# Shorter start-up and tail: order of initial memsets and loads, and the last block of the ScalarE stream peeled out of its loop

A Trainium2 kernel in raw Bass, reviewed for correctness before it was run.

## The reference

~~~python
import math
import jax, jax.numpy as jnp
from jax import lax
import numpy as np
D_MODEL = 1024
BATCH = 1
SEQ = 2048
DEPTH = 2
CHUNK = 64
N_A_LAYERS = DEPTH // 2
N_B_LAYERS = DEPTH - N_A_LAYERS
RET_HEADS = 4
RET_QK_DIM = D_MODEL // RET_HEADS
RET_V_DIM = 2 * RET_QK_DIM
RET_WIDTH = RET_HEADS * RET_V_DIM
SWA_HEADS = 16
SWA_KV_HEADS = 2
SWA_GROUP = SWA_HEADS // SWA_KV_HEADS
SWA_HEAD_DIM = 64
SWA_WIDTH = SWA_HEADS * SWA_HEAD_DIM
WINDOW = 128
WINDOW_CHUNKS = WINDOW // CHUNK
ROPE_THETA = 10000.0
EPS = 1e-6
NEG_INF = -1e30
kernel_name = "yoco_retention_swa_sink_hybrid"
def rmsnorm(x, g):
    xf = x.astype(jnp.float32)
    y = xf * lax.rsqrt(jnp.mean(xf * xf, axis=-1, keepdims=True) + EPS)
    return (y * g.astype(jnp.float32)).astype(x.dtype)
def rope_tables(seq, dim):
    inv = 1.0 / (ROPE_THETA ** (jnp.arange(0, dim, 2, dtype=jnp.float32) / dim))
    ang = jnp.arange(seq, dtype=jnp.float32)[:, None] * inv[None, :]
    return jnp.cos(ang), jnp.sin(ang)
def apply_rope(x, cos, sin):
    xf = x.astype(jnp.float32)
    x1, x2 = jnp.split(xf, 2, axis=-1)
    c = cos[:, None, :]
    s = sin[:, None, :]
    return jnp.concatenate([x1 * c - x2 * s, x2 * c + x1 * s], axis=-1).astype(x.dtype)
def retention_layer(h, w_in, w_out):
    B, S, _ = h.shape
    NC = S // CHUNK
    proj = h @ w_in
    q, k, v, g = jnp.split(proj, [D_MODEL, 2 * D_MODEL, 2 * D_MODEL + RET_WIDTH], axis=-1)
    cos, sin = rope_tables(S, RET_QK_DIM)
    q = apply_rope(q.reshape(B, S, RET_HEADS, RET_QK_DIM), cos, sin).astype(jnp.float32)
    k = apply_rope(k.reshape(B, S, RET_HEADS, RET_QK_DIM), cos, sin).astype(jnp.float32)
    k = k * (RET_QK_DIM ** -0.5)
    v = v.reshape(B, S, RET_HEADS, RET_V_DIM).astype(jnp.float32)
    log_gamma = jnp.log(1.0 - 2.0 ** (-5.0 - jnp.arange(RET_HEADS, dtype=jnp.float32)))
    idx = jnp.arange(CHUNK, dtype=jnp.float32)
    rel = idx[:, None] - idx[None, :]
    decay_in = jnp.where(rel[None] >= 0, jnp.exp(log_gamma[:, None, None] * jnp.maximum(rel, 0.0)[None]), 0.0)
    xi = jnp.exp(log_gamma[:, None] * (idx[None, :] + 1.0))
    zeta = jnp.exp(log_gamma[:, None] * (CHUNK - 1.0 - idx[None, :]))
    g_chunk = jnp.exp(log_gamma * CHUNK)
    qc = q.reshape(B, NC, CHUNK, RET_HEADS, RET_QK_DIM).transpose(0, 1, 3, 2, 4)
    kc = k.reshape(B, NC, CHUNK, RET_HEADS, RET_QK_DIM).transpose(0, 1, 3, 2, 4)
    vc = v.reshape(B, NC, CHUNK, RET_HEADS, RET_V_DIM).transpose(0, 1, 3, 2, 4)
    sc = jnp.einsum('bnhid,bnhjd->bnhij', qc, kc) * decay_in[None, None]
    o_inner = jnp.einsum('bnhij,bnhje->bnhie', sc, vc)
    def step(R, inp):
        q_i, k_i, v_i = inp
        o = jnp.einsum('bhid,bhde->bhie', q_i, R) * xi[None, :, :, None]
        R_new = g_chunk[None, :, None, None] * R + jnp.einsum(
            'bhjd,bhje->bhde', k_i * zeta[None, :, :, None], v_i)
        return R_new, o
    R0 = jnp.zeros((B, RET_HEADS, RET_QK_DIM, RET_V_DIM), jnp.float32)
    xs = (qc.transpose(1, 0, 2, 3, 4), kc.transpose(1, 0, 2, 3, 4), vc.transpose(1, 0, 2, 3, 4))
    _, o_cross = lax.scan(step, R0, xs)
    o = o_inner + o_cross.transpose(1, 0, 2, 3, 4)
    o = o.transpose(0, 1, 3, 2, 4).reshape(B, S, RET_HEADS, RET_V_DIM)
    mu = jnp.mean(o, axis=-1, keepdims=True)
    var = jnp.mean(jnp.square(o - mu), axis=-1, keepdims=True)
    o = ((o - mu) * lax.rsqrt(var + EPS)).reshape(B, S, RET_WIDTH).astype(h.dtype)
    y = o * jax.nn.silu(g)
    return y @ w_out
def banded(t, NC):
    B = t.shape[0]
    tc = t.reshape(B, NC, CHUNK, SWA_KV_HEADS, SWA_HEAD_DIM)
    padded = jnp.pad(tc, ((0, 0), (WINDOW_CHUNKS - 1, 0), (0, 0), (0, 0), (0, 0)))
    parts = [padded[:, w:w + NC] for w in range(WINDOW_CHUNKS)]
    return jnp.concatenate(parts, axis=2)
def shared_kv(h, kv_norm, w_kv):
    B, S, _ = h.shape
    NC = S // CHUNK
    hn = rmsnorm(h, kv_norm)
    kv = hn @ w_kv
    k, v = jnp.split(kv, 2, axis=-1)
    cos, sin = rope_tables(S, SWA_HEAD_DIM)
    k = apply_rope(k.reshape(B, S, SWA_KV_HEADS, SWA_HEAD_DIM), cos, sin)
    v = v.reshape(B, S, SWA_KV_HEADS, SWA_HEAD_DIM)
    return banded(k, NC), banded(v, NC)
def swa_sink_layer(h, w_in, sinks, w_out, kb, vb):
    B, S, _ = h.shape
    NC = S // CHUNK
    proj = h @ w_in
    q, g = jnp.split(proj, 2, axis=-1)
    cos, sin = rope_tables(S, SWA_HEAD_DIM)
    q = apply_rope(q.reshape(B, S, SWA_HEADS, SWA_HEAD_DIM), cos, sin)
    qc = q.reshape(B, NC, CHUNK, SWA_KV_HEADS, SWA_GROUP, SWA_HEAD_DIM)
    s = jnp.einsum('bnqgrd,bnkgd->bngrqk', qc, kb).astype(jnp.float32) * (SWA_HEAD_DIM ** -0.5)
    slot = jnp.arange(WINDOW_CHUNKS * CHUNK)
    off = WINDOW_CHUNKS - 1 - slot // CHUNK
    valid = (jnp.arange(NC)[:, None] - off[None, :]) >= 0
    s = jnp.where(valid[None, :, None, None, None, :], s, NEG_INF)
    sink = sinks.astype(jnp.float32).reshape(SWA_KV_HEADS, SWA_GROUP)[None, None, :, :, None, None]
    m = jnp.maximum(jnp.max(s, axis=-1, keepdims=True), sink)
    p = jnp.exp(s - m)
    probs = p / (jnp.sum(p, axis=-1, keepdims=True) + jnp.exp(sink - m))
    o = jnp.einsum('bngrqk,bnkgd->bnqgrd', probs.astype(vb.dtype), vb)
    o = o.reshape(B, S, SWA_WIDTH)
    y = o * jax.nn.silu(g)
    return y @ w_out
def setup_inputs(seed: int = 0) -> dict:
    key = jax.random.key(seed)
    ks = jax.random.split(key, 12)
    f32 = jnp.float32
    x = jax.random.normal(ks[0], (BATCH, SEQ, D_MODEL), f32)
    ret_norm = 1.0 + 0.02 * jax.random.normal(ks[1], (N_A_LAYERS, D_MODEL), f32)
    ret_w_in = jax.random.normal(ks[2], (N_A_LAYERS, D_MODEL, 2 * D_MODEL + 2 * RET_WIDTH), f32) * D_MODEL ** -0.5
    ret_w_out = jax.random.normal(ks[3], (N_A_LAYERS, RET_WIDTH, D_MODEL), f32) * RET_WIDTH ** -0.5
    kv_norm = 1.0 + 0.02 * jax.random.normal(ks[4], (D_MODEL,), f32)
    w_kv = jax.random.normal(ks[5], (D_MODEL, 2 * SWA_KV_HEADS * SWA_HEAD_DIM), f32) * D_MODEL ** -0.5
    swa_norm = 1.0 + 0.02 * jax.random.normal(ks[6], (N_B_LAYERS, D_MODEL), f32)
    swa_w_in = jax.random.normal(ks[7], (N_B_LAYERS, D_MODEL, 2 * SWA_WIDTH), f32) * D_MODEL ** -0.5
    swa_sinks = 2.0 + jax.random.normal(ks[8], (N_B_LAYERS, SWA_HEADS), f32)
    swa_w_out = jax.random.normal(ks[9], (N_B_LAYERS, SWA_WIDTH, D_MODEL), f32) * SWA_WIDTH ** -0.5
    final_norm = 1.0 + 0.02 * jax.random.normal(ks[10], (D_MODEL,), f32)
    return {"x": x, "ret_norm": ret_norm, "ret_w_in": ret_w_in, "ret_w_out": ret_w_out,
            "kv_norm": kv_norm, "w_kv": w_kv, "swa_norm": swa_norm, "swa_w_in": swa_w_in,
            "swa_sinks": swa_sinks, "swa_w_out": swa_w_out, "final_norm": final_norm}
def reference(x, ret_norm, ret_w_in, ret_w_out, kv_norm, w_kv, swa_norm, swa_w_in,
              swa_sinks, swa_w_out, final_norm):
    h = x
    kb = None
    vb = None
    for layer in range(DEPTH):
        if layer < N_A_LAYERS:
            h = h + retention_layer(rmsnorm(h, ret_norm[layer]), ret_w_in[layer], ret_w_out[layer])
            if layer == N_A_LAYERS - 1:
                kb, vb = shared_kv(h, kv_norm, w_kv)
        else:
            j = layer - N_A_LAYERS
            h = h + swa_sink_layer(rmsnorm(h, swa_norm[j]), swa_w_in[j], swa_sinks[j],
                                   swa_w_out[j], kb, vb)
    return rmsnorm(h, final_norm)
_drawn_inputs = setup_inputs
def setup_inputs(seed=0):
    import zlib
    import numpy as np
    out = dict(_drawn_inputs(seed))
    spreads = {}
    factors = {'kv_norm': 8.0, 'swa_norm': 8.0, 'swa_sinks': 8.0, 'final_norm': 2.923}
    for name, (base, spread) in spreads.items():
        noise = np.random.default_rng([zlib.crc32(name.encode()), seed]).standard_normal(out[name].shape)
        drawn = base * np.exp(spread * noise) if base else spread * noise
        out[name] = __import__('jax').numpy.asarray(drawn.astype(out[name].dtype))
    for name, factor in factors.items():
        out[name] = (out[name] * factor).astype(out[name].dtype)
    return out
~~~

## The kernel before

This version passed the check below.

Parts that the change does not touch are left out, as marked.

~~~python
from contextlib import ExitStack
import numpy as np
import concourse.bass as bass
from concourse import mybir
F32 = mybir.dt.float32
F32R = mybir.dt.float32r
I32 = mybir.dt.int32
ALU = mybir.AluOpType
ACT = mybir.ActivationFunctionType
AX_X = mybir.AxisListType.X
P = 128
SEQ, D = 2048, 1024
BT = 512
BLOCKS = SEQ // BT
TT = BT // P
KT = D // P
HEADS, DK, DV = 4, 256, 512
RC = 256
SH, SKV, SD = 16, 2, 64
CH = 64
NCH = BT // CH
EPS = 1e-6
RSQRT_STEPS = 15
NEG = -1e30
CHUNK = 2048
HEAD_CHUNKS = 8
POST_CHUNKS = 14
KV, Q0, Q1, O0 = 0, 1, 5, 10
GATE_CHUNK = [3, 3, 4, 4, 7, 7, 8, 9]
HALF_CHUNKS = (8, 9)
class Count:
    def __init__(self, sem, head=0, post=0, unit=1, credit=0):
        self.sem, self.head, self.post = sem, head, post
        self.unit, self.credit = unit, credit
        self.total = HEADS * head + post
class Place:
    def __init__(self, section, b=0, h=None):
        self.section, self.b, self.h = section, b, h
    def __call__(self, c, n):
        if self.section == "start":
            return n * c.unit
        base = c.credit + n
        if self.section == "post":
            base += HEADS * c.head
        assert base > 0
        value = self.b * (c.total * c.unit) + base * c.unit
        if self.section == "head" and c.head:
            value = value + self.h * (c.head * c.unit)
        return value
def build(nc, x, x_t, stream, rope_a, rope_b, mask, ident, ret_cols, gains, sinks, fnorm, out):
    with ExitStack() as ctx:
        def sb(name, shape, dt=F32):
            return ctx.enter_context(nc.sbuf_tensor(name, shape, dt))
        def count(name, **kw):
            return Count(ctx.enter_context(nc.semaphore(name)), **kw)
        ps = ctx.enter_context(nc.psum_tensor("ps", [P, 8, 512], F32))
# ... lines 57 to 59 left out
        hres = sb("hres", [P, TT, D])
        xhi = sb("xhi", [P, KT, BT], F32R)
        xlo = sb("xlo", [P, KT, BT], F32R)
        state = sb("state", [P, HEADS * 2 * DV])
        kwin = sb("kwin", [P, SKV, 10, CH])
        vwin = sb("vwin", [P, 2, 2, TT, P], F32R)
        idt = sb("idt", [P, P])
        ones = sb("ones", [P, P])
        cosa = sb("cosa", [P, 2, BT])
        cosb = sb("cosb", [P, 2, TT * 32])
        tri = sb("tri", [P, 2 * RC])
        rcol = sb("rcol", [P, HEADS * 16])
        gain = sb("gain", [P, 3, KT])
        sink = sb("sink", [P, 2, 4])
        nprev = sb("nprev", [P, 1])
        mhalf = sb("mhalf", [P, 4])
        ssq = sb("ssq", [P, 4])
        rstd = sb("rstd", [P, 4])
# ... lines 78 to 96 left out
        rinv = sb("rinv", [P, 4])
        junk = sb("junk", [P, 16])
        fr = sb("fr", [P, 12288], F32R)
        qhl = [fr[:, i * 1024:(i + 1) * 1024].rearrange("p (d t) -> p d t", d=2) for i in range(2)]
# ... lines 101 to 129 left out
        consts = count("consts_loaded")
        inits = count("memory_initialised")
        w_loaded = [count(f"w_loaded{i}", head=4, post=7, unit=16) for i in range(2)]
        w_scaled = count("w_scaled", post=10)
        w_hi = count("w_hi", head=8, post=14)
        w_split = count("w_split", head=8, post=14, credit=2)
        w_used = count("w_used", head=8, post=14, credit=2)
        ropes_loaded = count("ropes_loaded", post=2, unit=16, credit=2)
        x_loaded = count("x_loaded", post=1, unit=16, credit=1)
        out_stored = count("out_stored", post=4, unit=16, credit=1)
        fn_loaded = count("fn_loaded", post=1, unit=16)
        xt_loaded = [count(f"xt_loaded{i}", post=1, unit=16, credit=1) for i in range(2)]
        sq_done = count("x_squares", post=8, credit=8)
        sq_added = count("x_squares_added", post=7, credit=7)
        ss_mm = count("x_square_sums", post=1, credit=1)
        xms_done = count("x_mean_squares", post=1, credit=1)
        xrstd_done = count("x_inverse_rms", post=1, credit=1)
        xdiag_done = count("x_inverse_rms_spread", post=1, credit=1)
        xrow_mm = count("x_inverse_rms_row", post=1, credit=1)
        xrow_done = count("x_inverse_rms_row_stored", post=1, credit=1)
        xn_done = count("x_normed", post=8, credit=8)
        x_hi = count("x_hi", post=16, credit=8)
        x_lo = count("x_lo", post=16, credit=8)
        sq_sum = count("sq_sum", post=8)
        rsqrt_step = count("rsqrt_step", post=2 * RSQRT_STEPS)
# ... lines 155 to 175 left out
        u_mm = count("state_update", head=2)
        a_new = count("state_new", head=2, credit=1)
        r_hi = count("r_hi", head=2)
        r_lo = count("r_lo", head=2)
        o_cross = count("o_cross_terms", head=1)
        o_mm = count("o_tile", head=4, credit=1)
        o_stat = count("o_stats", head=4)
        o_mv = count("o_mean_var", head=4)
# ... lines 184 to 195 left out
        out_mm = count("out_tile", head=6)
        h_add = count("h_added", head=8, credit=5)
        kv_mm = count("kv_tile", post=3)
        k_parts = count("k_rope_products", post=2)
# ... lines 200 to 216 left out
        qk_masked = count("qk_masked", post=2)
        mx_done = count("row_max", post=16)
        mxs_done = count("row_max_sink", post=16)
        nm_done = count("neg_max", post=16)
        sd_done = count("sink_shifted", post=16)
        e_done = count("exps", post=16)
        den_done = count("denominator", post=16)
        rinv_done = count("denominator_inverse", post=16)
        p_done = count("probabilities", post=16)
        p_tr = count("probabilities_transposed", post=16)
        pt_hi = count("pt_hi", post=16)
        pt_lo = count("pt_lo", post=16)
        pv = count("pv", post=16)
        y2 = count("pv_read", post=32)
        y2_gated = count("held_gated", post=4)
        y2_hi = count("y2_hi", post=8)
        y2_lo = count("y2_lo", post=8)
        o2_mm = count("window_out_tile", post=6)
        h2_add = count("h_added_window", post=8, credit=5)
        fin = count("final_normed", post=4)
        nprev_set = count("nprev_set", post=1, credit=1)
        credited = [w_split, w_used, out_stored, a_new, o_mm, h_add, h2_add, nprev_set]
        INITS, CONSTS = 7, 5
        passed = ctx.enter_context(nc.semaphore("waits_passed"))
        block = ctx.enter_context(nc.Block())
        def chunk_view(c, kt):
            return [w[c % 2][:, :].rearrange("p (k n) -> p k n", k=kt) for w in (whi, wlo)]
        @block.sync
        def _(sp):
            for dst, src in ((idt[:, :], ident), (tri[:, :], mask), (rcol[:, :], ret_cols),
                             (gain[:, :, :], gains), (sink[:, :, :], sinks)):
                sp.dma_start(dst, src).then_inc(consts.sem, 16)
            def load_chunk(at, c, src, width=CHUNK):
                sp.wait_ge(w_split.sem, at(w_split, c - 1))
                sp.dma_start(raw[c % 2][:, 0:width], src).then_inc(w_loaded[c % 2].sem, 16)
            sp.wait_ge(inits.sem, INITS)
            with sp.Fori(0, BLOCKS) as b:
                with sp.Fori(0, HEADS) as h:
                    at = Place("head", b, h)
                    for c in range(HEAD_CHUNKS):
                        load_chunk(at, c, stream[bass.ds(h * (HEAD_CHUNKS * P) + c * P, P), :])
                at = Place("post", b)
                for c in range(POST_CHUNKS):
                    row = HEADS * HEAD_CHUNKS + c - (c > HALF_CHUNKS[0])
                    src = stream[row * P:(row + 1) * P, :]
                    if c in HALF_CHUNKS:
                        half = c - HALF_CHUNKS[0]
                        load_chunk(at, c, src[:, half * CHUNK // 2:(half + 1) * CHUNK // 2], CHUNK // 2)
                    else:
                        load_chunk(at, c, src)
        @block.gpsimd
        def _(pool):
            pool.memset(state[:, :], 0.0).then_inc(inits.sem, 1)
            pool.memset(kwin[:, :, :, :], 0.0).then_inc(inits.sem, 1)
            pool.memset(vwin[:, :, :, :, :].bitcast(F32), 0.0).then_inc(inits.sem, 1)
            pool.memset(nprev[:, :], NEG).then_inc(inits.sem, 1)
            pool.memset(mhalf[:, :], -0.5).then_inc(inits.sem, 1)
            pool.memset(ones[:, :], 1.0).then_inc(inits.sem, 1)
            for n, c in enumerate(credited):
                pool.memset(junk[:, n:n + 1], 0.0).then_inc(c.sem, c.credit * c.unit)
            pool.memset(junk[:, len(credited):len(credited) + 1], 0.0).then_inc(inits.sem, 1)
            pool.wait_ge(inits.sem, INITS)
            pool.wait_ge(consts.sem, 16 * CONSTS)
            def split_chunk(at, c, width=CHUNK):
                pool.wait_ge(w_loaded[c % 2].sem, at(w_loaded[c % 2], c // 2 + 1))
                pool.wait_ge(w_used.sem, at(w_used, c - 1))
                pool.sem_inc(passed, 1)
                src = raw[c % 2][:, 0:width]
                hi, lo = whi[c % 2][:, 0:width], wlo[c % 2][:, 0:width]
                pool.tensor_scalar(hi, src, 1.0, 1.0, ALU.mult, ALU.mult).then_inc(w_hi.sem, 1)
                pool.wait_ge(w_hi.sem, at(w_hi, c + 1))
                pool.tensor_tensor(lo, src, hi.bitcast(F32), ALU.subtract).then_inc(w_split.sem, 1)
            def split_chunk_with_gain(at, c, norm, first_kt, kts, width=CHUNK):
                pool.wait_ge(w_loaded[c % 2].sem, at(w_loaded[c % 2], c // 2 + 1))
                pool.wait_ge(w_used.sem, at(w_used, c - 1))
                pool.sem_inc(passed, 1)
                src = raw[c % 2][:, 0:width]
                hi, lo = whi[c % 2][:, 0:width], wlo[c % 2][:, 0:width]
                tiles = src.rearrange("p (k n) -> p k n", k=kts)
                for k in range(kts):
                    ins = pool.tensor_scalar(tiles[:, k, :], tiles[:, k, :], gain[:, norm, first_kt + k:first_kt + k + 1], 1.0, ALU.mult, ALU.mult)
                ins.then_inc(w_scaled.sem, 1)
                pool.wait_ge(w_scaled.sem, at(w_scaled, c + 1))
                pool.sem_inc(passed, 1)
                pool.tensor_scalar(hi, src, 1.0, 1.0, ALU.mult, ALU.mult).then_inc(w_hi.sem, 1)
                pool.wait_ge(w_hi.sem, at(w_hi, c + 1))
                pool.tensor_tensor(lo, src, hi.bitcast(F32), ALU.subtract).then_inc(w_split.sem, 1)
            def x_root(at):
                pool.wait_ge(xms_done.sem, at(xms_done, 1))
                pool.tensor_tensor(xrstd[:, :], xms[:, :], mhalf[:, :], ALU.pow).then_inc(xrstd_done.sem, 1)
            x_root(Place("start"))
            with pool.Fori(0, BLOCKS) as b:
                with pool.Fori(0, HEADS) as h:
                    at = Place("head", b, h)
                    for c in range(HEAD_CHUNKS):
                        split_chunk(at, c)
                        if c == 5:
                            pool.wait_ge(o_var.sem, at(o_var, 1))
                            pool.tensor_tensor(ors[:, :], ov2[:, :], mhalf[:, :], ALU.pow).then_inc(o_rstd.sem, 1)
                at = Place("post", b)
                for c in range(POST_CHUNKS):
# ... lines 318 to 325 left out
        def _(pe):
            def three(dst, lhs, rhs, start, stop):
                pe.matmul(dst, lhs[0], rhs[0], start=start, stop=False)
                pe.matmul(dst, lhs[0], rhs[1], start=False, stop=False)
                return pe.matmul(dst, lhs[1], rhs[0], start=False, stop=stop)
            def over_tokens(t, bank, c, width, xs, first_kt, kts, start, stop):
                w = chunk_view(c, kts)
                for k in range(kts):
                    tok = slice(t * P, (t + 1) * P)
                    mm = three(ps[:, bank, 0:width], [v[:, first_kt + k, tok] for v in xs],
                               [v[:, k, 0:width] for v in w], start and k == 0, stop and k == kts - 1)
                return mm
            xs = [xhi, xlo]
            def next_square_sums(at):
                pe.wait_ge(sq_added.sem, at(sq_added, 7))
                for t in range(TT):
                    mm = pe.matmul(ps[:, 0, t:t + 1], sqacc[:, t * P:(t + 1) * P], ones[:, 0:1], start=True, stop=True)
                mm.then_inc(ss_mm.sem, 1)
            def next_rms_row(at):
                pe.wait_ge(xdiag_done.sem, at(xdiag_done, 1))
                for t in range(TT):
                    mm = pe.matmul(ps[:, 0, t * P:(t + 1) * P], rdiag[:, t, :], idt[:, :], start=True, stop=True)
                mm.then_inc(xrow_mm.sem, 1)
            pe.wait_ge(consts.sem, 16 * CONSTS)
            pe.wait_ge(inits.sem, INITS)
            next_square_sums(Place("start"))
            next_rms_row(Place("start"))
            with pe.Fori(0, BLOCKS) as b:
                with pe.Fori(0, HEADS) as h:
                    at = Place("head", b, h)
                    pe.wait_ge(h_add.sem, at(h_add, -4))
# ... lines 357 to 369 left out
                    for t in range(TT):
                        if t % 2 == 0:
                            pe.wait_ge(rope_mul.sem, at(rope_mul, t + 2))
                        mm = over_tokens(t, t, 2, DV, xs, 0, 4, True, False)
                    mm.then_inc(w_used.sem, 1)
                    pe.wait_ge(rope_rot.sem, at(rope_rot, 4))
# ... lines 376 to 393 left out
                    for t in range(TT):
                        mm = over_tokens(t, t, 3, DV, xs, 4, 4, False, True)
                        mm.then_inc(v_mm.sem if t < 3 else w_used.sem, 1)
                    def update(c):
# ... lines 398 to 403 left out
                    def cross(t):
                        for d in range(2):
                            mm = three(ps[:, 4 + t, :], [v[:, d, t * P:(t + 1) * P] for v in qhl],
                                       [v[:, d, :] for v in rhl], d == 0, False)
                        return mm
                    def inner(t):
                        c = t // 2
                        for k in range(t % 2 + 1):
                            mm = three(ps[:, 4 + t, :], [v[:, c, k, (t % 2) * P:(t % 2 + 1) * P] for v in shl],
                                       [v[:, 2 * c + k, :] for v in vhl], False, k == t % 2)
                        mm.then_inc(o_mm.sem, 1)
                    pe.wait_ge(kt_lo.sem, at(kt_lo, 1))
# ... lines 416 to 475 left out
                def query_tile(i, half, t):
                    mm = over_tokens(t, (4 if i == 0 else 0) + t, Q0 + half, BT, xs, 4 * half, 4, half == 0, half == 1)
                    if half == 1 and t < 3:
                        mm.then_inc(q2_mm.sem, 1)
# ... lines 480 to 496 left out
                for t in range(TT):
                    mm = pe.matmul(ps[:, 1, t * P:(t + 1) * P], rdiag[:, t, :], idt[:, :], start=True, stop=True)
                mm.then_inc(rrow_mm.sem, 1)
                pe.wait_ge(w_split.sem, at(w_split, Q0 + 2))
# ... lines 501 to 528 left out
                def scores(s):
# ... lines 530 to 535 left out
                    for r in range(2):
                        mm = pe.matmul(ps[:, 4 + s % 2, r * 256:(r + 1) * 256],
                                       qt[:, i, n, 2 * r:2 * r + 2, :].rearrange("p f c -> p (f c)"),
                                       kwin[:, :, n // 2:n // 2 + step + 1:step, :], start=True, stop=True)
                    mm.then_inc(qk.sem, 1)
                def transpose_p(s):
# ... lines 542 to 547 left out
                def values(s):
# ... lines 549 to 554 left out
                    three(ps[:, 7, :], [vwin[:, w, n % 2, n // 2, :] for w in range(2)],
                          [v[:, s % 2, :] for v in pthl], True, True).then_inc(pv.sem, 1)
                def window_out(n, half, t):
                    w = chunk_view(2 * half + n, 4)
# ... lines 559 to 606 left out
                        window_out(n, 1, t)
                        if n == 0 and t == 1:
                            pe.wait_ge(h2_add.sem, at(h2_add, 1))
                            next_square_sums(at)
                        if n == 0 and t == 3:
                            next_rms_row(at)
        @block.scalar
        def _(act):
            def square_sums(at, first):
                for t in range(TT):
                    if first == 4:
                        act.wait_ge(h2_add.sem, at(h2_add, 5 + t))
                    act.activation(squares[:, t, :], hres[:, t, :], ACT.Square, accum_out=ssq[:, t:t + 1]).then_inc(sq_sum.sem, 1)
            def load_xt(i, blk):
                act.dma_start(xt[:, 4 * i:4 * i + 4, :],
                              x_t[bass.ds(blk * P, P), i * 4 * BT:(i + 1) * 4 * BT].rearrange("p (k t) -> p k t", k=4)
                              ).then_inc(xt_loaded[i].sem, 16)
            def load_ropes(blk):
                act.dma_start(cosa[:, :, :], rope_a[bass.ds(blk * P, P), :].rearrange("p (a t) -> p a t", a=2)).then_inc(ropes_loaded.sem, 16)
                act.dma_start(cosb[:, :, :], rope_b[bass.ds(blk * P, P), :].rearrange("p (a t) -> p a t", a=2)).then_inc(ropes_loaded.sem, 16)
            def load_x(blk):
                act.dma_start(hres[:, :, :], x[bass.ds(blk * BT, BT), :].rearrange("(t p) d -> p t d", p=P)).then_inc(x_loaded.sem, 16)
            def next_squares(at):
                for n in range(KT):
                    k = (n + 4) % KT
                    if k % 4 == 0:
                        act.wait_ge(xt_loaded[k // 4].sem, at(xt_loaded[k // 4], 1))
                    if n >= 3:
                        act.wait_ge(sq_added.sem, at(sq_added, n - 2))
                    dst = sqacc if n == 0 else sqtmp[:, n % 2, :]
                    act.activation(dst, xt[:, k, :], ACT.Square).then_inc(sq_done.sem, 1)
            def next_hi(at, first):
                for k in range(KT):
                    act.wait_ge(xn_done.sem, at(xn_done, k + 1))
                    act.activation(xhi[:, k, :], xt[:, k, :], ACT.Copy, scale=gain[:, 0, k:k + 1]).then_inc(x_hi.sem, 1)
            load_xt(0, 0)
            load_xt(1, 0)
            load_ropes(0)
            load_x(0)
            act.wait_ge(consts.sem, 16 * CONSTS)
            act.wait_ge(inits.sem, INITS)
            next_squares(Place("start"))
            next_hi(Place("start"), 0)
            with act.Fori(0, BLOCKS) as b:
                with act.Fori(0, HEADS) as h:
                    at = Place("head", b, h)
                    col = lambda n: rcol[:, bass.ds(h * 16 + n, 1)]
                    st = state[:, bass.ds(h * (2 * DV), 2 * DV)]
                    act.wait_ge(o_mm.sem, at(o_mm, 0))
                    act.wait_ge(rope_rot.sem, at(rope_rot, 2))
                    act.activation(qhl[0], rot, ACT.Copy).then_inc(q_hi.sem, 1)
                    act.wait_ge(rope_rot.sem, at(rope_rot, 4))
                    act.activation(khl[0], krot, ACT.Copy).then_inc(k_hi.sem, 1)
                    act.wait_ge(a_new.sem, at(a_new, 0))
                    act.sem_inc(passed, 1)
                    act.activation(rhl[0].rearrange("p d e -> p (d e)"), st, ACT.Copy, scale=col(12)).then_inc(r_hi.sem, 1)
                    act.wait_ge(kt_mm.sem, at(kt_mm, 1))
                    act.activation(kthl[0].rearrange("p t d -> p (t d)"), ps[:, 6:8, :].rearrange("p a c -> p (a c)"),
                                   ACT.Copy).then_inc(kt_hi.sem, 1)
                    act.wait_ge(s_mm.sem, at(s_mm, 2))
                    for c in range(2):
                        act.wait_ge(s_masked.sem, at(s_masked, c + 1))
                        act.activation(shl[0][:, c].rearrange("p k q -> p (k q)"), smask[:, c, :], ACT.Copy).then_inc(s_hi.sem, 1)
                    for t in range(TT):
                        if t < 3:
                            act.wait_ge(v_mm.sem, at(v_mm, t + 1))
                        else:
                            act.wait_ge(w_used.sem, at(w_used, 4))
                        act.sem_inc(passed, 1)
                        act.activation(vhl[0][:, t, :], ps[:, t, :], ACT.Copy, scale=col(t)).then_inc(v_hi.sem, 1)
                    act.wait_ge(a_new.sem, at(a_new, 1))
                    act.wait_ge(o_cross.sem, at(o_cross, 1))
                    act.sem_inc(passed, 1)
                    act.activation(rhl[0].rearrange("p d e -> p (d e)"), st, ACT.Copy, scale=col(12)).then_inc(r_hi.sem, 1)
                    def yt_to_hi(t):
                        act.wait_ge(yt_mm.sem, at(yt_mm, t + 1))
                        act.activation(ythl[0][:, :, t * P:(t + 1) * P], ps[:, 4 + t, :].rearrange("p (e c) -> p e c", e=4),
                                       ACT.Copy).then_inc(yt_hi.sem, 1)
                    act.wait_ge(o_bias.sem, at(o_bias, 1))
# ... lines 686 to 731 left out
                for s in range(18):
# ... lines 733 to 737 left out
                            act.activation(probs[:, s % 2, j, :], ps[:, 4 + s % 2, j * P:(j + 1) * P], ACT.Exp, bias=nm[:, s % 2, j:j + 1],
                                           accum_out=esum[:, s % 2, j:j + 1])
                        act.wait_ge(sd_done.sem, at(sd_done, s + 1))
                        act.activation(esk[:, s % 2, :], sd[:, s % 2, :], ACT.Exp).then_inc(e_done.sem, 1)
                    if s >= 1 and s < 17:
                        act.wait_ge(p_tr.sem, at(p_tr, s))
                        if s >= 3:
                            act.wait_ge(pv.sem, at(pv, s - 2))
                        act.activation(pthl[0][:, (s - 1) % 2, :], ps[:, 6, :], ACT.Copy).then_inc(pt_hi.sem, 1)
                    if 4 <= s < 8:
                        store_q(1, s - 4)
                    if s == 16:
                        for f in range(4, 8):
                            gate_silu(f)
                    if 10 <= s < 14:
                        if s == 10:
                            act.wait_ge(y2.sem, at(y2, 16))
                        split_y(s - 10)
                    if s == 16:
                        act.wait_ge(qk.sem, at(qk, 16))
                        load_xt(1, b + 1)
                        act.wait_ge(g2_scaled.sem, at(g2_scaled, 8))
                        load_ropes(b + 1)
                for f in range(4, 8):
                    act.wait_ge(y2_gated.sem, at(y2_gated, f - 3))
                    split_y(f)
                load_xt(0, b + 1)
                next_squares(at)
                next_hi(at, 8)
                act.wait_ge(sq_added.sem, at(sq_added, 7))
                act.dma_start(fn[:, :], fnorm.partition_broadcast(P)).then_inc(fn_loaded.sem, 16)
                square_sums(at, 4)
                for t in range(TT):
                    act.wait_ge(fin.sem, at(fin, t + 1))
                    act.dma_start(out[bass.ds(b * BT + t * P, P), :], hres[:, t, :]).then_inc(out_stored.sem, 16)
                act.wait_ge(out_stored.sem, at(out_stored, 4))
                load_x(b + 1)
            act.wait_ge(out_stored.sem, 16 * (1 + 4 * BLOCKS))
            act.wait_ge(x_loaded.sem, 16 * (1 + BLOCKS))
            act.wait_ge(ropes_loaded.sem, 16 * (2 + 2 * BLOCKS))
        @block.vector
        def _(dve):
            def less_hi(dst, src, hi, c):
                return dve.tensor_tensor(dst, src, hi.bitcast(F32), ALU.subtract).then_inc(c.sem, 1)
            def scaled_less_hi(dst, src, scale, hi, c):
                return dve.scalar_tensor_tensor(dst, src, scale, hi.bitcast(F32), ALU.mult, ALU.subtract).then_inc(c.sem, 1)
            def inverse_root(at, n, squares):
                base = n * RSQRT_STEPS
                def step(i, ins):
                    ins.then_inc(rsqrt_step.sem, 1)
                    dve.wait_ge(rsqrt_step.sem, at(rsqrt_step, base + i))
                dve.wait_ge(sq_sum.sem, at(sq_sum, squares))
                step(1, dve.tensor_scalar(ms[:, :], ssq[:, :], 1.0 / D, EPS, ALU.mult, ALU.add))
                step(2, dve.tensor_scalar(nwa[:, :].bitcast(I32), ms[:, :].bitcast(I32), 1, None, ALU.logical_shift_right))
                step(3, dve.tensor_scalar(nwb[:, :].bitcast(I32), nwa[:, :].bitcast(I32), -1.0, float(0x5F3759DF), ALU.mult, ALU.add))
                for i in range(3):
                    src, dst = nwb, rstd if i == 2 else nwb
                    step(4 * i + 4, dve.tensor_tensor(nwa[:, :], src[:, :], src[:, :], ALU.mult))
                    step(4 * i + 5, dve.tensor_tensor(nwa[:, :], nwa[:, :], ms[:, :], ALU.mult))
                    step(4 * i + 6, dve.tensor_scalar(nwa[:, :], nwa[:, :], -0.5, 1.5, ALU.mult, ALU.add))
                    step(4 * i + 7, dve.tensor_tensor(dst[:, :], src[:, :], nwa[:, :], ALU.mult))
            def add_next_squares(at):
                for k in range(1, KT):
                    dve.wait_ge(sq_done.sem, at(sq_done, k + 1))
                    if k > 1:
                        dve.wait_ge(sq_added.sem, at(sq_added, k - 1))
                    dve.tensor_tensor(sqacc, sqacc, sqtmp[:, k % 2, :], ALU.add).then_inc(sq_added.sem, 1)
            def next_mean_square(at):
                dve.wait_ge(ss_mm.sem, at(ss_mm, 1))
                dve.tensor_scalar(xms[:, :], ps[:, 0, 0:4], 1.0 / D, EPS, ALU.mult, ALU.add).then_inc(xms_done.sem, 1)
            def spread(root, c):
                dve.tensor_tensor(rdiag, ones[:, :].unsqueeze(1).broadcast_to([P, TT, P]),
                                  root[:, :].unsqueeze(2).broadcast_to([P, TT, P]), ALU.mult).then_inc(c.sem, 1)
            def spread_next_root(at):
# ... lines 812 to 823 left out
            dve.wait_ge(consts.sem, 16 * CONSTS)
            dve.wait_ge(inits.sem, INITS)
            at = Place("start")
            add_next_squares(at)
# ... lines 828 to 830 left out
            for k in range(KT):
                if k + 1 < KT:
                    next_norm(at, k + 1)
                next_lo(at, 0, k)
            with dve.Fori(0, BLOCKS) as b:
                with dve.Fori(0, HEADS) as h:
                    at = Place("head", b, h)
                    col = lambda n, m=1: rcol[:, bass.ds(h * 16 + n, m)]
                    st = state[:, bass.ds(h * (2 * DV), 2 * DV)]
                    r_flat = [r.rearrange("p d e -> p (d e)") for r in rhl]
                    def rope(n, dst):
                        both = [P, 2, BT]
                        dve.tensor_tensor(rot, ps[:, 2 * n:2 * n + 2, :], cosa[:, 0:1, :].broadcast_to(both), ALU.mult).then_inc(rope_mul.sem, 1)
                        dve.tensor_tensor(sinp, ps[:, 2 * n:2 * n + 2, :], cosa[:, 1:2, :].broadcast_to(both), ALU.mult).then_inc(rope_mul.sem, 1)
# ... lines 845 to 911 left out
                    def add_to_h(n, t):
# ... lines 913 to 917 left out
                        dve.tensor_tensor(cols, cols, ps[:, 4 * n + t, :], ALU.add).then_inc(h_add.sem, 1)
                    dve.wait_ge(x_loaded.sem, at(x_loaded, 0))
                    gate_y(0)
                    gate_y(1)
# ... lines 922 to 996 left out
                def row_max(s):
# ... lines 998 to 1000 left out
                    if n == 0:
                        dve.wait_ge(nprev_set.sem, at(nprev_set, 0))
                        dve.tensor_scalar(src[:, :, CH:2 * CH], src[:, :, CH:2 * CH], nprev[:, 0:1], None, ALU.add).then_inc(qk_masked.sem, 1)
                        dve.wait_ge(qk_masked.sem, at(qk_masked, i + 1))
                    if s >= 1:
# ... lines 1006 to 1036 left out
                for s in range(18):
# ... lines 1038 to 1052 left out
                    if 10 <= s < 14:
                        if s == 10:
                            dve.wait_ge(y2.sem, at(y2, 16))
                        split_y(s - 10)
                dve.memset(nprev[:, :], 0.0).then_inc(nprev_set.sem, 1)
                dve.wait_ge(y2.sem, at(y2, 32))
                dve.wait_ge(g2_silu.sem, at(g2_silu, 8))
# ... lines 1060 to 1090 left out
def tables():
    def rope(dim):
        inv = (1.0 / (np.float32(10000.0) ** (np.arange(0, dim, 2, dtype=np.float32) / np.float32(dim)))).astype(np.float32)
        ang = (np.arange(SEQ, dtype=np.float32)[:, None] * inv[None, :]).astype(np.float32)
        return np.cos(ang), np.sin(ang)
    cs = np.stack([v.T for v in rope(DK)], axis=1)
    again = lambda v: np.concatenate([v, v[-P:]], axis=0)
    rope_a = cs.reshape(P, 2, BLOCKS, BT).transpose(2, 0, 1, 3).reshape(BLOCKS * P, 2 * BT)
    cs = np.stack(rope(SD), axis=0)
    rope_b = cs.reshape(2, BLOCKS, TT, P, 32).transpose(1, 3, 0, 2, 4).reshape(BLOCKS * P, 2 * TT * 32)
    j, k, i = np.arange(P)[:, None, None], np.arange(2)[None, :, None], np.arange(RC)[None, None, :]
    mask = (k * P + j <= i).astype(np.float32).reshape(P, 2 * RC)
    cols = np.zeros((P, HEADS, 16))
    for h in range(HEADS):
        g = 1.0 - 2.0 ** (-5.0 - h)
        for t in range(TT):
            row = (t % 2) * P + np.arange(P)
            cols[:, h, t] = g ** -(row + 1.0) * DK ** -0.5
            cols[:, h, 4 + t] = g ** (2.0 * (row + 1.0))
            cols[:, h, 8 + t] = g ** (row + 1.0)
        cols[:, h, 12] = g ** float(RC)
    return {"rope_a": again(rope_a), "rope_b": again(rope_b), "mask": mask, "ident": np.eye(P), "ret_cols": cols.reshape(P, -1)}
def lay_out(inputs):
    w_in, w_out = inputs["ret_w_in"][0], inputs["ret_w_out"][0]
    a = w_in.reshape(KT, P, -1).transpose(1, 0, 2)
    o = w_out.reshape(-1, P, D).transpose(1, 0, 2)
    qh, vh = slice(0, 4), slice(4, 8)
    chunks = []
    for h in range(HEADS):
        chunks += [a[:, :, h * DK:(h + 1) * DK], a[:, :, D + h * DK:D + (h + 1) * DK]]
        for base in (2 * D, 2 * D + HEADS * DV):
            chunks += [a[:, s, base + h * DV:base + (h + 1) * DV] for s in (qh, vh)]
        chunks += [o[:, 4 * h:4 * h + 4, n * 512:(n + 1) * 512] for n in range(2)]
    swa = inputs["swa_w_in"][0].reshape(D, 2, SKV, SH // SKV, SD).transpose(0, 1, 3, 2, 4).reshape(D, 2 * D)
    b = swa.reshape(KT, P, 2 * D).transpose(1, 0, 2)
    rows = inputs["swa_w_out"][0].reshape(SKV, SH // SKV, SD, D).transpose(1, 0, 2, 3).reshape(D, D)
    w = rows.reshape(KT, P, D).transpose(1, 0, 2)
    kv = inputs["w_kv"].reshape(KT, P, -1).transpose(1, 0, 2)
    gate = lambda first, tiles: b[:, :, D + first * P:D + (first + tiles) * P]
    chunks += [kv] + [b[:, s, 0:512] for s in (qh, vh)] + [gate(0, 2), gate(2, 2)]
    chunks += [b[:, s, 512:1024] for s in (qh, vh)] + [gate(4, 2)]
    chunks += [np.stack([gate(6, 1), gate(7, 1)], axis=1)]
    chunks += [w[:, s, n * 512:(n + 1) * 512] for s in (qh, vh) for n in range(2)]
    stream = np.concatenate([c.reshape(P, CHUNK) for c in chunks], axis=0)
    gains = np.stack([v.reshape(KT, P).T for v in (inputs["ret_norm"][0], inputs["kv_norm"], inputs["swa_norm"][0])], axis=1)
    s = inputs["swa_sinks"][0].reshape(SKV, 2, 2, 2).transpose(3, 1, 2, 0).reshape(2, 1, 8)
    sinks = np.broadcast_to(s, (2, CH, 8)).reshape(P, 2, 4)
    x = inputs["x"][0]
    x_t = x.reshape(BLOCKS, BT, KT, P).transpose(0, 3, 2, 1).reshape(BLOCKS * P, KT * BT)
    x_t = np.concatenate([x_t, x_t[-P:]], axis=0)
    return {"x": np.concatenate([x, x[-BT:]], axis=0), "x_t": x_t, "stream": stream, "gains": gains, "sinks": sinks,
            "fnorm": inputs["final_norm"]}
def kernel(**inputs):
    import concourse.bacc as bacc
    from concourse.bass_utils import run_bass_kernel_spmd as run
    nc = bacc.Bacc("TRN2", target_bir_lowering=False, num_devices=1, dynamic_dma_scratch_size=1024)
    given = {k: np.asarray(v) for k, v in inputs.items()}
    arrays = {k: np.ascontiguousarray(v) for k, v in lay_out(given).items()}
    arrays.update({k: np.ascontiguousarray(v, dtype=np.float32) for k, v in tables().items()})
    aps = {k: nc.dram_tensor(f"in_{k}", list(v.shape), F32, kind="ExternalInput").ap() for k, v in arrays.items()}
    res = nc.dram_tensor("out_0", [SEQ, D], F32, kind="ExternalOutput").ap()
    build(nc, out=res, **aps)
    r = run(nc, [{f"in_{k}": v for k, v in arrays.items()}], core_ids=[0])
    return r.results[0]["out_0"].reshape(1, SEQ, D)
~~~

## The change

The edit lets the weight stream start sooner by issuing the semaphore credits first on GpSimd and having the sync engine wait only for them. On ScalarE the transposed-x halves load in the order the squares consume them, and the rope tables and residual rows load after the first squares. The last block is emitted outside the loop with a constant index, so the reload of x that nothing uses disappears. The padding of `x` and the final wait on that reload go with it.

~~~diff
--- before.py
+++ after.py
@@ -248,9 +248,9 @@
                 sp.dma_start(dst, src).then_inc(consts.sem, 16)
             def load_chunk(at, c, src, width=CHUNK):
                 sp.wait_ge(w_split.sem, at(w_split, c - 1))
                 sp.dma_start(raw[c % 2][:, 0:width], src).then_inc(w_loaded[c % 2].sem, 16)
-            sp.wait_ge(inits.sem, INITS)
+            sp.wait_ge(inits.sem, 1)
             with sp.Fori(0, BLOCKS) as b:
                 with sp.Fori(0, HEADS) as h:
                     at = Place("head", b, h)
                     for c in range(HEAD_CHUNKS):
@@ -265,17 +265,17 @@
                     else:
                         load_chunk(at, c, src)
         @block.gpsimd
         def _(pool):
+            for n, c in enumerate(credited):
+                pool.memset(junk[:, n:n + 1], 0.0).then_inc(c.sem, c.credit * c.unit)
+            pool.memset(junk[:, len(credited):len(credited) + 1], 0.0).then_inc(inits.sem, 1)
+            pool.memset(mhalf[:, :], -0.5).then_inc(inits.sem, 1)
+            pool.memset(ones[:, :], 1.0).then_inc(inits.sem, 1)
+            pool.memset(nprev[:, :], NEG).then_inc(inits.sem, 1)
             pool.memset(state[:, :], 0.0).then_inc(inits.sem, 1)
             pool.memset(kwin[:, :, :, :], 0.0).then_inc(inits.sem, 1)
             pool.memset(vwin[:, :, :, :, :].bitcast(F32), 0.0).then_inc(inits.sem, 1)
-            pool.memset(nprev[:, :], NEG).then_inc(inits.sem, 1)
-            pool.memset(mhalf[:, :], -0.5).then_inc(inits.sem, 1)
-            pool.memset(ones[:, :], 1.0).then_inc(inits.sem, 1)
-            for n, c in enumerate(credited):
-                pool.memset(junk[:, n:n + 1], 0.0).then_inc(c.sem, c.credit * c.unit)
-            pool.memset(junk[:, len(credited):len(credited) + 1], 0.0).then_inc(inits.sem, 1)
             pool.wait_ge(inits.sem, INITS)
             pool.wait_ge(consts.sem, 16 * CONSTS)
             def split_chunk(at, c, width=CHUNK):
                 pool.wait_ge(w_loaded[c % 2].sem, at(w_loaded[c % 2], c // 2 + 1))
@@ -638,17 +638,17 @@
             def next_hi(at, first):
                 for k in range(KT):
                     act.wait_ge(xn_done.sem, at(xn_done, k + 1))
                     act.activation(xhi[:, k, :], xt[:, k, :], ACT.Copy, scale=gain[:, 0, k:k + 1]).then_inc(x_hi.sem, 1)
+            load_xt(1, 0)
             load_xt(0, 0)
-            load_xt(1, 0)
-            load_ropes(0)
-            load_x(0)
             act.wait_ge(consts.sem, 16 * CONSTS)
             act.wait_ge(inits.sem, INITS)
             next_squares(Place("start"))
+            load_ropes(0)
+            load_x(0)
             next_hi(Place("start"), 0)
-            with act.Fori(0, BLOCKS) as b:
+            def one_block(b, last):
                 with act.Fori(0, HEADS) as h:
                     at = Place("head", b, h)
                     col = lambda n: rcol[:, bass.ds(h * 16 + n, 1)]
                     st = state[:, bass.ds(h * (2 * DV), 2 * DV)]
@@ -769,12 +769,15 @@
                 square_sums(at, 4)
                 for t in range(TT):
                     act.wait_ge(fin.sem, at(fin, t + 1))
                     act.dma_start(out[bass.ds(b * BT + t * P, P), :], hres[:, t, :]).then_inc(out_stored.sem, 16)
-                act.wait_ge(out_stored.sem, at(out_stored, 4))
-                load_x(b + 1)
+                if not last:
+                    act.wait_ge(out_stored.sem, at(out_stored, 4))
+                    load_x(b + 1)
+            with act.Fori(0, BLOCKS - 1) as b:
+                one_block(b, False)
+            one_block(BLOCKS - 1, True)
             act.wait_ge(out_stored.sem, 16 * (1 + 4 * BLOCKS))
-            act.wait_ge(x_loaded.sem, 16 * (1 + BLOCKS))
             act.wait_ge(ropes_loaded.sem, 16 * (2 + 2 * BLOCKS))
         @block.vector
         def _(dve):
             def less_hi(dst, src, hi, c):
@@ -1137,9 +1140,9 @@
     sinks = np.broadcast_to(s, (2, CH, 8)).reshape(P, 2, 4)
     x = inputs["x"][0]
     x_t = x.reshape(BLOCKS, BT, KT, P).transpose(0, 3, 2, 1).reshape(BLOCKS * P, KT * BT)
     x_t = np.concatenate([x_t, x_t[-P:]], axis=0)
-    return {"x": np.concatenate([x, x[-BT:]], axis=0), "x_t": x_t, "stream": stream, "gains": gains, "sinks": sinks,
+    return {"x": x, "x_t": x_t, "stream": stream, "gains": gains, "sinks": sinks,
             "fnorm": inputs["final_norm"]}
 def kernel(**inputs):
     import concourse.bacc as bacc
     from concourse.bass_utils import run_bass_kernel_spmd as run
~~~

## The check

The check is the build for the chip, then a run in the instruction-level simulator with its race detector on. The run must end, and the outputs must be finite and agree with the reference within bounds. The ways it can end:

A. it passes
B. a data race: two accesses to the same memory (SBUF, PSUM or DRAM) that nothing orders, a PSUM bank conflict among them
C. a semaphore race: a wait that different increments can meet, or an increment or clear that is not ordered with a wait and can change what the wait sees
D. deadlock or hang: instructions wait on each other for ever, whether the build finds the cycle, the simulator stops, or the run times out
E. NaN or inf turns up in an output or on the way
F. wrong values: finite, but they differ from the reference by more than the check allows
G. a read of memory that was never written or still holds another tile's data, or an access out of bounds
H. the build refuses the kernel: no space, an operand or instruction that the hardware rules do not allow, or a check of the builder such as low-precision accumulation
I. the chip stops the program with an error

## The review, before the run

**Early start of the weight stream.** SP now passes at `sp.wait_ge(inits.sem, 1)`.
- Every increment of `inits` comes from GpSimd in queue order. The first is now the junk memset that follows the eight credit memsets, so value 1 has one possible source.
- `load_chunk` also waits on `w_split`. With credit 2 the targets at b=0, h=0 are 1, 2, 3, …. The credit meets the first two, and the third needs the split of chunk 0, which frees `raw[0]`.
- SP writes only the constants and `raw`, and none of the memsets shown names `raw`. The `raw` allocation is not shown; an alias with `state`, `kwin` or `vwin` would be a race, but nothing suggests one.

**Reordered memsets.** `inits` still gets seven increments: junk, mhalf, ones, nprev, state, kwin, vwin.
- PE, ACT, DVE and Pool all still wait for `INITS` before touching those tensors.
- The `nprev_set` credit now precedes the memset of `nprev`. DVE has already passed `dve.wait_ge(inits.sem, INITS)`, so its read and its later memset stay ordered.
- The `out_stored` credit of 16 still lands before ACT stores anything, because ACT waits for all seven.

**Initial loads on ACT.**
- `next_squares` starts at k=4, so it needs `xt_loaded[1]` first and `xt_loaded[0]` at n=4. Both are issued before it, and each has its own semaphore.
- Moving `load_ropes(0)` and `load_x(0)` after the squares creates no cycle. The squares wait on `sq_added`, whose DVE loop waits only on `sq_done` and itself. The visible start-up code on PE and Pool needs neither load.
- `hres`, `cosa` and `cosb` are separate tensors. The visible `hres` consumer waits with `x_loaded` at 16(b+1). The rope wait is not shown but is unchanged.

**Peeled block: counts.**
- ACT runs b=0,1,2 in the loop and then b=3. The other engines still run four trips, and every increment in the body but the one in `load_x` occurs four times.
- `x_loaded`: one initial load plus three reloads gives 64. DVE's largest visible target is 16·3+16 = 64. The removed tail wait was for 80, which would now hang, so removing it is required. The load for block 3 is waited on by DVE.
- `out_stored`: the skipped in-block wait at b=3 is 16·(12+5) = 272. The tail wait is 16·(1+16) = 272, so the stores are still drained.
- `ropes_loaded`: 32 + 4·32 = 160, equal to the tail wait 16·(2+8).
- For b<3, `load_x(b + 1)` still follows the wait for all four stores of `hres`.

**Bounds.**
- The largest row block of `x` is now 3, rows 1536 to 2047, which fits the unpadded 2048.
- The peeled block still calls `load_xt(…, 4)` and `load_ropes(4)`. `x_t` and both rope tables keep their extra P rows (640 in all), so rows 512 to 639 exist.
- The output offset is 1536 + t·128, within 2048.

**Python and the builder.**
- `one_block` takes `b` as an argument and defines `at`, `col` and `st` locally. The earlier helpers receive `at`.
- In the peeled block `Place.__call__` computes `3 * total + base` as a plain integer and then adds `self.h * (...)`. That is integer plus register expression, where the old form was expression plus expression. It needs reflected addition on the expression class, an ordinary operator but one no other visible line uses.
- Integer offsets in `bass.ds` and integer wait targets already occur in the start section.
- Two successive loops on one engine and a doubled ACT body add instructions but no memory or semaphores.

**Numerics and uninitialised reads.** No arithmetic changes, and no tensor is read before its memset or load.

The place that deserves the least trust is the peeled block: its integer-plus-register wait targets, and hidden body lines that might need `b` to be a register or might wait on the dropped fifth load of x.

Chances: A 93%, B 2%, C 1%, D 1%, E 0.3%, F 0.5%, G 0.7%, H 1.3%, I 0.2%.

Forecast: A.

## The result

The version passed the check.

## Which parts matter

Each of these was run through the same check:

- the change without its part at lines 269 to 269 (from `pool.memset(state[:, :], 0.0).then_inc(inits.sem, 1)`) of the kernel before: deadlocked ("DeadlockException: Deadlock detected! / simulate(): machine quiescent with 5 timeline(s) still parked — deadlock: /   core 0 I-237: parked on SemWait { wait: SyncWait { sync_type: semaphore, id: 101, ant_name: Some("memory_initialised"), wait_mode: sem_ge_imm, wait_value: Some(7), wait_reg: None }, receive_overhead_ns: 8 }")
- the change without its part at lines 272 to 277 (from `pool.memset(nprev[:, :], NEG).then_inc(inits.sem, 1)`) of the kernel before: failed with a data race ("RaceCondition: Single-core race (core 0) / WRITE(nprev) without proper synchronization with prior op WRITE(nprev) which is Pool instruction #16, but this WRITE is only synchronized with Pool instructions through #4. / Prior Instruction I-243 :  PL Memset out=[dt.float32@nprev_set:[[1, 128], [1, 1]]] mode=Const constant=4048155338  update:S[memory_initialised]++1")
- the change without its part at lines 773 to 1141 (from `act.wait_ge(out_stored.sem, at(out_stored, 4))`) of the kernel before: deadlocked ("DeadlockException: Deadlock detected! / simulate(): machine quiescent with 41 timeline(s) still parked — deadlock: /   core 0 I-2489: parked on SemWait { wait: SyncWait { sync_type: semaphore, id: 110, ant_name: Some("out_stored"), wait_mode: sem_ge_imm, wait_value: Some(272), wait_reg: None }, receive_overhead_ns: 4 }")

## Why

The passing run settles that the whole edit builds, ends, shows no race to the simulator's detector and agrees with the reference. The line-by-line accounts below come from the code, except where a run is named.

**The initial memsets.** `inits` gets seven increments: the junk memset, `mhalf`, `ones`, `nprev`, `state`, `kwin`, `vwin`. PE, ACT, DVE and Pool wait for `INITS`, which is 7. Because the target equals the total, passing it means those seven memsets have finished. Two runs show that both halves of the move are needed.
- Without the inserted lines at 269, the old lines are deleted and nothing replaces them. Only `state`, `kwin` and `vwin` increment, so the count stops at 3. The wait with `wait_value: Some(7)` on `memory_initialised` comes after those three memsets in Pool's order and near the start of PE, ACT and DVE. No later code can raise the count, and the run deadlocked. The credits are missing there too.
- Without the deletion at 272 to 277, the old lines remain as a second copy, credits included. `inits` then has eleven increments, and a wait for 7 can pass before the second copy runs. The race report names a prior `WRITE(nprev)` as Pool instruction #16. Apart from Pool's two memsets, the write of `nprev` in the printed code is `dve.memset(nprev[:, :], 0.0)`. The message does not name the second writer, and its "through #4" is not derived here.

**The early weight stream.** SP now passes at `sp.wait_ge(inits.sem, 1)`, but `load_chunk` still waits on `w_split` before each DMA. The credit of 2 admits the loads of chunks 0 and 1. The third load needs the split of chunk 0, which has read `raw[0]`. SP's loop writes only `raw`, which the printed memsets do not name. The allocation of `raw` is not printed; the pass with the race detector on shows that no race from an overlap was reported in this layout.

**The start-up loads.** `next_squares` begins at k=4, so it waits on `xt_loaded[1]` and then on `xt_loaded[0]`. Both DMAs are issued before it. The rope and residual loads now follow the squares, whose printed waits are on `xt_loaded` and on DVE's `sq_added`.

**The peeled block.** ACT emits blocks 0 to 2 in `act.Fori(0, BLOCKS - 1)` and block 3 by `one_block(BLOCKS - 1, True)`, so each body increment but the one in the skipped `load_x` still occurs four times.
- `out_stored` ends at 16 + 16·16 = 272, which the tail wait demands.
- `x_loaded` ends at 16 + 3·16 = 64, which DVE's printed wait reaches at b=3.
- The deleted tail wait asked for 80 and could not be met now; keeping it alone was not run.
- `x` needs no padding, since block 3 ends at row 2047. `load_xt` and `load_ropes` still use block index 4, so their tables keep the extra rows.

The run without lines 773 to 1141 kept `def one_block(b, last)` but lost both calls. ACT then goes from the definition straight to the tail wait and issues no store. `out_stored` keeps only its credit of 16 against `wait_value: Some(272)`, so the run deadlocked. This shows that the calls are needed. It does not test the skipped reload or the shorter `x` separately.

**Not settled.** Reordering the ACT loads, relaxing SP's wait and trimming `x` were not run on their own. No timing is shown, so any gain is open.

## On a chip

The pass does not show whether the earlier weight loads save time on a chip; the Trainium skill's page on DMA bandwidth and descriptors says DMAs issued from the SP and ACT queues share the same 16 engines and interleave. Nothing shown reports a run on a chip.

## The review in hindsight

The forecast was right. The deciding step was counting the semaphores that the edit touches: `out_stored` at 272 against a tail wait of 272, `x_loaded` at 64 against the deleted 80, and `inits` at seven against `INITS`. The runs with parts left out bear on two of those numbers. The versions whose `inits` count is three or eleven fail, though they also lose or repeat the credits, and dropping the block calls leaves the 272 wait unmet.

The place the review trusted least, the peeled block with its integer-plus-register wait targets and hidden body lines, built and ran. The possible overlap of `raw` with the memset tensors was left open because the allocation is not printed, and the race detector reported no race.

The review was right that value 1 of `inits` has one possible source. What guards the reuse of `raw` is the `w_split` wait inside `load_chunk`, and the review stated that wait and its credit.

## What to carry to other kernels

When one-time initialisation is moved, count the increments of its semaphore again and check that the total equals the target of each wait meant to cover all of it. A wait for less, such as SP's for 1, needs its own argument. Here three increments against a wait for seven deadlocked, and a leftover second copy, giving eleven, raced. When a loop body becomes a function with a peeled last trip, check that calls cover every trip and compare each final semaphore value with each tail wait. With the calls missing, the wait for 272 was never met.
